# A change to a kernel

A Trainium2 kernel in raw Bass for eight cores. Each change is traced through the code before it is run; then its result is given, and at the end why.

## The inputs

From the reference program:

~~~python
D_MODEL = 1024
BATCH = 1
SEQ = 128
DEPTH = 1
DEC_BATCH = 1
DEC_SEQ = 1024
PAST_LEN = 256
GRID_W = 64
CHUNK = 128
EPS = 1e-6
N_DIR = 2
SSD_D_INNER = 1024
SSD_HEADDIM = 64
SSD_HEADS = SSD_D_INNER // SSD_HEADDIM
SSD_GROUPS = 4
SSD_STATE = 64
SSD_CONV = 3
SSD_CONV_CH = SSD_D_INNER + 2 * SSD_GROUPS * SSD_STATE
ML_HEADS = 8
ML_DV = 128
ML_DK = 64
ML_V_WIDTH = ML_HEADS * ML_DV
ML_QK_WIDTH = ML_HEADS * ML_DK
D_FF = 2816
FFN_CONV = 3
IN_SPLITS = (SSD_D_INNER, SSD_CONV_CH, N_DIR * SSD_HEADS, ML_QK_WIDTH, ML_QK_WIDTH, ML_V_WIDTH,
             ML_V_WIDTH, N_DIR * ML_HEADS, N_DIR * ML_HEADS, 2 * D_MODEL)
IN_COLS = sum(IN_SPLITS)
kernel_name = 'hybrid_ssd_mlstm_diffusion_step'
~~~

The reference program's inputs, by name, type and shape, before any split over the cores:

~~~text
x_prompt: float32 [1, 128, 1024]
x_sample: float32 [1, 1024, 1024]
state_ssd: float32 [1, 1, 2, 16, 64, 64]
state_mlstm_C: float32 [1, 1, 2, 8, 128, 64]
state_mlstm_n: float32 [1, 1, 2, 8, 64]
state_mlstm_m: float32 [1, 1, 2, 8]
c: float32 [1, 1024]
c_ctx: float32 [1024]
w_ada: float32 [1, 1024, 6144]
b_ada: float32 [1, 6144]
norm_mix: float32 [1, 1024]
w_in: float32 [1, 1024, 7744]
ssd_conv_w: float32 [1, 3, 1536]
ssd_conv_b: float32 [1, 1536]
ssd_dt_bias: float32 [1, 2, 16]
ssd_a_log: float32 [1, 2, 16]
ssd_d: float32 [1, 16]
ssd_norm: float32 [1, 1024]
w_o_ssd: float32 [1, 1024, 1024]
ml_i_bias: float32 [1, 2, 8]
ml_f_bias: float32 [1, 2, 8]
ml_norm: float32 [1, 1024]
w_o_ml: float32 [1, 1024, 1024]
w_out: float32 [1, 1024, 1024]
norm_ffn: float32 [1, 1024]
w_up: float32 [1, 1024, 5632]
ffn_conv_w: float32 [1, 3, 3, 2816]
ffn_conv_b: float32 [1, 2816]
w_down: float32 [1, 2816, 1024]
final_norm: float32 [1024]
~~~

## The kernel

This version passes the check below. Parts that the changes do not touch are left out, as marked.

~~~python
from contextlib import ExitStack
import numpy as np
import concourse.bass as bass
from concourse import mybir
F32 = mybir.dt.float32
F32R = mybir.dt.float32r
BF16 = mybir.dt.bfloat16
ACT = mybir.ActivationFunctionType
ALU = mybir.AluOpType
AX = mybir.AxisListType
CORES = 8
P = 128
D = 1024
KD = D // P
CTX = 128
LAT = 1024
GRID_W = 64
# ... lines 18 to 20 left out
OWN_L = OWN_R * GRID_W
WIN = OWN_L + 2 * GRID_W
OUTER = LAT - WIN
OWN_C = CTX // CORES
SEL = OWN_C + 2
# ... lines 26 to 28 left out
ALL = T + SEL + EDGE
# ... lines 30 to 32 left out
M = SEL + WIN
# ... lines 34 to 38 left out
NB = 3
AB = ALL // NB
# ... lines 41 to 43 left out
GROUP = 32
MH, DV, DK = 8, 128, 64
# ... lines 46 to 49 left out
FT = FF // P
# ... lines 51 to 63 left out
for _n, _w in (("ident", P), ("le", P), ("gt", P), ("ge", P), ("lt", P), ("ones", P), ("row127", P),
               ("row0", P), ("sign", 1), ("fwd", 1), ("bwd", 1), ("eps", 1), ("half0", 1), ("half1", 1), ("i16", 16),
               ("s8", 2), ("selp", SEL), ("le_sel", SEL), ("ge_sel", SEL), ("lone", 1), ("s36", SEL), ("before", NO), ("after", NO), ("seg_l", SEGS), ("seg_r", SEGS)):
# ... lines 67 to 71 left out
TX, TK, TQ, TZ, TO, TG = 1, 13, 17, 21, 29, 37
TC = TX + 10
NT = 53
SCAN_COLS = ((0, 0, W1), (1, O0, OUTER // 2), (2, O0 + OUTER // 2, OUTER // 2))
# ... lines 76 to 83 left out
RING, OUT_RING, XC_RING, K_RING, V_RING, UP_RING = 4, 3, 3, 3, 3, 4
O_RING = RING
STORED = {"m": 16 * 2, "ssd": 16 * 3, "ml": 16 * 4, "y": 16 * (4 + KD)}
def build(nc, a, o):
    scr = {
# ... lines 89 to 92 left out
        "gate": nc.dram_tensor("scr_gate", [2, P, KD, M], F32).ap(),
        "v": nc.dram_tensor("scr_v", [NA, P, D], F32).ap(),
    }
    with ExitStack() as ctx:
# ... lines 97 to 100 left out
        k["con"] = ctx.enter_context(nc.sbuf_tensor("con", [P, NCON], F32))
# ... lines 102 to 106 left out
        raw = ctx.enter_context(nc.sbuf_tensor("raw", [P, RING, KD, P], F32))
        flat = branch[:, :, :, :].rearrange("p a b c -> p (a b c)")
        early = {"u": flat[:, 0:3 * ALL].rearrange("p (r t) -> p r t", r=3),
                 "out": flat[:, 0:OUT_RING * T].rearrange("p (r t) -> p r t", r=OUT_RING),
                 "stored": [nc.alloc_semaphore(f"stored{i}") for i in range(OUT_RING)],
                 "xc": raw[:, :, :, :].rearrange("p a b c -> p (a b c)")[:, 0:XC_RING * 10 * C].rearrange(
                     "p (r i t) -> p r i t", r=XC_RING, i=10),
                 "xc_in": [nc.alloc_semaphore(f"xc_in{i}") for i in range(XC_RING)]}
        OPEN.clear()
        with ExitStack() as proj:
            cond = proj.enter_context(nc.sbuf_tensor("cond", [P, KD, GROUP], F32))
# ... lines 118 to 124 stand in the diff
        clear_sems(nc)
        ahead = {"raw": raw,
                 "gate": ctx.enter_context(nc.sbuf_tensor("gate_ml", [P, KD, M], F32)),
                 "raw_in": open_sems(nc, *[f"o_raw{i}" for i in range(O_RING)])}
        ahead["gate_in"], = open_sems(nc, "o_gate_ml")
        with ExitStack() as scan:
            ml = {"kc": scan.enter_context(nc.sbuf_tensor("kc", [P, K_RING, 4, C], F32)),
# ... lines 132 to 142 left out
        place = ctx.enter_context(nc.sbuf_tensor("place", [P, NFC], F32))
        up = {n: ctx.enter_context(nc.sbuf_tensor(f"{n}_u", [P, UP_RING, KD, P], dt)) for n, dt in
              (("raw", F32), ("wh", F32R), ("wl", F32R))}
        up["raw_in"] = open_sems(nc, *[f"u_raw{i}" for i in range(UP_RING)])
# ... lines 147 to 153 left out
def const(k, name, rows=slice(0, P), n=None, i=0):
    n = n or (P if CC[name] < 8 * P else 1)
    return k["con"][rows, CC[name] + i:CC[name] + i + n]
class Chain:
    def __init__(self, eng, sem):
        self.eng, self.sem, self.n = eng, sem, 0
# ... lines 160 to 162 left out
    def sync(self):
        self.eng.wait_ge(self.sem, self.n)
# ... lines 165 to 169 left out
    sems = [nc.alloc_semaphore(n) for n in names]
    OPEN.extend(sems)
    return sems
def clear_sems(nc, first=0):
    nc.clear_and_free_semaphores(OPEN[first:])
    nc.all_engine_barrier()
# ... lines 176 to 181 stand in the diff
        for bank, t0, n in cols:
            ins = pe.matmul(acc[:, bank, 0:n], w, act[:, kt, t0:t0 + n],
                            start=(kt == 0 and s), stop=(last_k and e))
    return ins
def ada_unit(pe, acc, cond, w, n):
    for kk in range(2):
        kt = 2 * (n % 4) + kk
        rows = slice(GROUP * (kt % 4), GROUP * (kt % 4 + 1))
        ins = pe.matmul(acc[rows, :], cond[:, kt, :], w[:, 4 * kk:4 * kk + 4, :], start=(kt < 4), stop=(kt >= 4),
                        skip_group_check=True)
    return ins
def ada_sum(pe, k, pmod, line, b):
    for j in range(4):
        ins = pe.matmul(pmod[:, 4 * b + j, :], line[:, j * P:(j + 1) * P], const(k, "s8", n=2), start=True, stop=True)
    return ins
def norm_mix(nc, a, k, cond, uh, ul, raw, raw_in, first, u):
# ... lines 198 to 206 stand in the diff
        ones = ctx.enter_context(nc.sbuf_tensor("ones_nm", [P, P], F32))
# ... lines 208 to 215 stand in the diff
            "mod_done", "cond_ready", "scl_ready", "xn_ready", "u_ready", "hi_done", "lo_s", "lo_v", "lo_p", "chain_nm")
        x_in = open_sems(nc, *[f"x_in{i}" for i in range(KD)])
        wa_in = open_sems(nc, *[f"wa_in{i}" for i in range(OWN_RING)])
        unit_done, line_ready, cond_zero, ones_ready = open_sems(
            nc, "unit_done", "line_ready", "cond_zero", "ones_ready")
        block = ctx.enter_context(nc.Block())
        UNITS = 16
        LINES = (0, 2, 1, 3)
        HALF = KD // 2
        def unit(j):
            return 4 * LINES[j // 4] + j % 4
        def low_u_done(eng, i):
            if i < HALF:
                eng.wait_ge(lo_s, i + 1)
            elif i % 2:
                eng.wait_ge(lo_p, (i - HALF) // 2 + 1)
            else:
                eng.wait_ge(lo_v, (i - HALF) // 2 + 1)
        def pmod_at(half, i):
            return pmod[:, half, 2 * i:2 * i + 2]
        PART = ((0, slice(0, S0 + SEL)), (1, slice(S0 + SEL, ALL)))
        def low_part(eng, i):
            eng.wait_ge(hi_done, i + 1)
            return eng.tensor_tensor(ul[:, i, :], u[:, i % 3, :], uh[:, i, :].bitcast(F32), ALU.subtract)
        @block.sync
        def _(sp):
            sp.dma_start(craw[:, :, :], a["cond"]).then_inc(cond_in, 16)
            for i in range(KD):
                sp.dma_start(x[:, i, :], a["xT"][:, i, :]).then_inc(x_in[i], 16)
            sp.dma_start(k["con"][:, :], a["consts"]).then_inc(con_in, 16)
            for j in range(UNITS):
                if j >= OWN_RING:
                    sp.wait_ge(unit_done, j - OWN_RING + 1)
# ... lines 249 to 260 stand in the diff
            act.wait_ge(cond_zero, 1)
            act.activation(cond[:, :, 0:2], craw[:, :, :], ACT.Silu).then_inc(cond_ready, 1)
            for i in range(KD):
                act.wait_ge(x_in[i], 16)
                if i >= 3:
                    act.wait_ge(*((ss_done, (i - 3) // 2 + 1) if (i - 3) % 2 else (sq_used, (i - 3) // 2 + 1)))
                act.activation(sq[:, i % 3, :], x[:, i, :], ACT.Square).then_inc(sq_ready, 1)
            act.wait_ge(ss_done, HALF)
            act.wait_ge(con_in, 16)
            act.activation(rstd[:, :].rearrange("p (b n) -> p b n", n=AB), ss, ACT.Ln, bias=const(k, "eps"), scale=1.0 / D).then_inc(log, 1)
            act.wait_ge(log, 1)
            act.activation(rstd[:, :], rstd[:, :], ACT.Exp, scale=-0.5).then_inc(rstd_ready, 1)
            def line_out(b):
                if b >= 2:
                    act.wait_ge(mod_done, b - 1)
                act.wait_ge(unit_done, 4 * b + 4)
                act.activation(line[:, b % 2, :], acc[:, b % 2, :], ACT.Copy).then_inc(line_ready, 1)
            def modulated_high(i):
                if i % HALF == 0:
                    act.wait_ge(scl_ready, 2 * (i // HALF) + 2)
                scaled = i < HALF
                act.wait_ge(u_ready if scaled else xn_ready, i % HALF + 1)
                for s, t in PART:
# ... lines 284 to 301 stand in the diff
            for p in range(HALF):
                pe.wait_ge(sq_used, p + 1)
                for bank in range(NB):
                    m = pe.matmul(ss[:, bank, :], ones[:, :], sq[:, (2 * p + 1) % 3, bank * AB:(bank + 1) * AB],
# ... lines 306 to 338 stand in the diff
            dve.memset(cond[:, :, :], 0.0).then_inc(cond_zero, 1)
            dve.memset(ones[:, :], 1.0).then_inc(ones_ready, 1)
            for p in range(HALF):
                dve.wait_ge(sq_ready, 2 * p + 2)
                pair = sq[:, (2 * p + 1) % 3, :]
                dve.tensor_tensor(pair, pair, sq[:, 2 * p % 3, :], ALU.add).then_inc(sq_used, 1)
            def modulation(half):
                dve.wait_ge(mod_done, 2 * half + 2)
                dve.wait_ge(par_in, 16)
                i0 = HALF * half
                for n0 in (i0, KD + i0):
                    src = pmod[:, half, 2 * n0:2 * (n0 + HALF)].rearrange("p (i s) -> p i s", s=2)
                    link.put(dve.tensor_tensor(k["mod"][:, n0:n0 + HALF, :], src,
                                               spread(col(k, "b_ada", n0, HALF).unsqueeze(2), [P, HALF, 2]), ALU.add))
                link.sync()
                for s in range(2):
                    dve.scalar_tensor_tensor(out=scl[:, i0:i0 + HALF, s], in0=k["mod"][:, KD + i0:KD + i0 + HALF, s],
                                             scalar=1.0, in1=col(k, "norm_mix", i0, HALF), op0=ALU.add,
                                             op1=ALU.mult).then_inc(scl_ready, 1)
                dve.wait_ge(scl_ready, 2 * half + 2)
            def scaled(i):
                if i >= 3:
                    low_u_done(dve, i - 3)
                for s, t in PART:
                    m = dve.scalar_tensor_tensor(out=u[:, i % 3, t], in0=x[:, i, t], scalar=scl[:, i, s:s + 1],
                                                 in1=rstd[:, t], op0=ALU.mult, op1=ALU.mult)
                m.then_inc(u_ready, 1)
            def shifted_low(i):
                dve.wait_ge(hi_done, i + 1)
                for s, t in PART:
                    m = dve.scalar_tensor_tensor(out=ul[:, i, t], in0=u[:, i % 3, t], scalar=k["mod"][:, i, s:s + 1],
                                                 in1=uh[:, i, t].bitcast(F32), op0=ALU.add, op1=ALU.subtract)
                m.then_inc(lo_s, 1)
            def modulated(i):
                dve.wait_ge(xn_ready, i - HALF + 1)
                low_u_done(dve, i - 3)
                for s, t in PART:
                    m = dve.tensor_scalar(u[:, i % 3, t], x[:, i, t], scl[:, i, s:s + 1], k["mod"][:, i, s:s + 1],
                                          ALU.mult, ALU.add)
                m.then_inc(u_ready, 1)
# ... lines 379 to 399 stand in the diff
            pool.wait_ge(rstd_ready, 1)
            for i in range(HALF, KD):
                pool.tensor_tensor(x[:, i, :], x[:, i, :], rstd[:, :], ALU.mult).then_inc(xn_ready, 1)
            for i in range(HALF + 1, KD, 2):
                pool.wait_ge(u_ready, i + 1)
                low_part(pool, i).then_inc(lo_p, 1)
            pool.wait_ge(lo_p, HALF // 2)
def schedule():
# ... lines 408 to 419 stand in the diff
def tile_cols(i):
    if TC <= i < TK:
        return QUERY_COLS
    return MIX_COLS if i >= TQ else SCAN_COLS
V_BLOCKS, V_WIDTH, V_PARTS = 2, 512, 4
def load_v(sp, a, raw, raw_in, m):
    b, p = m // V_PARTS, m % V_PARTS
    n = len(schedule()[0]) + m
    H = KD // V_PARTS
    sp.dma_start(raw[:, n % RING, :, :].rearrange("p a b -> p (a b)"),
                 a["w_in_v"][b][:, p * H:(p + 1) * H, :].rearrange("p k w -> p (k w)")).then_inc(raw_in[n % RING], 16)
# ... lines 431 to 444 stand in the diff
        ML = slice(32, 48)
        SSD = slice(0, 32)
        row = {n: ctx.enter_context(nc.sbuf_tensor("row_" + n, [48, T], F32)) for n in
               ("a", "b", "e", "u", "l", "sp")}
        row["w"] = ctx.enter_context(nc.sbuf_tensor("row_w", [48, OUTER], F32))
        row["x"] = row["g2"] = row["a"]
        row["d"], row["mf"], row["mb"] = row["b"], row["e"], row["u"]
        row["mm"] = row["l"][:, OUTER:T]
        counted = ctx.enter_context(nc.sbuf_tensor("g_counted", [48, OUTER], F32))
# ... lines 454 to 462 left out
        pg = ctx.enter_context(nc.psum_tensor("pg", [P, 512], F32))
        tok = pg[:, 0:NA * 48].rearrange("p (c r) -> p c r", c=NA)
        tok_m = modbank[:, 96:96 + NC * 16].rearrange("p (c r) -> p c r", c=NC)
        GATE_STEPS = {TQ + 1 + n: name for n, name in enumerate(("dt_ig", "dec", "ecum", "end", "dbc", "outer"))}
        G0 = min(GATE_STEPS)
        hi_done, lo_done, tile_done = first["hi"], first["lo"], first["done"]
        evac_done, mod_done, pad_zero, pad_ready, conv_done, ob_ready, chain, counted_in, v_done, v_used = open_sems(
            nc, "evac_done", "mod2_done", "pad_zero", "pad_ready", "conv_done", "ob_ready", "chain_pc", "counted_in",
            "v_done", "v_used")
        unit_done, line_ready = open_sems(nc, "ada_unit", "ada_line")
        chain_rows, ex, u1, ln_in, ln_out, a_exp, rows_done, tok_done, tok_out, ends_done, em_out = open_sems(
            nc, "chain_rows", "g_exp", "g_u1", "g_ln_in", "g_ln_out", "g_aexp", "rows_done", "g_tok_done",
            "g_tok_out", "g_ends_done", "g_em_out")
        block = ctx.enter_context(nc.Block())
        jobs, units = schedule()
# ... lines 478 to 484 stand in the diff
        V0 = NT - TX
        def v_acc(n):
            return acc[(n // 3 + NT) % 2][:, n % 3, :]
# ... lines 488 to 501 stand in the diff
                return
# ... lines 503 to 520 stand in the diff
                    sp.wait_ge(hi_done, j + 1)
                    sp.wait_ge(lo_done, j + 1)
                else:
                    sp.wait_ge(unit_done, j - 15)
                src = a["w_in_ch"][i] if kind == "w" else a["w_ada"][i]
                sp.dma_start(raw[:, n % RING, :, :], src).then_inc(raw_in[n % RING], 16)
            for n in range(VALL):
                sp.wait_ge(hi_done, NT + n - RING + 1)
                sp.wait_ge(lo_done, NT + n - RING + 1)
                load_v(sp, a, raw, raw_in, n)
            sp.wait_ge(hi_done, NT + VALL)
            sp.wait_ge(lo_done, NT + VALL)
# ... lines 533 to 541 left out
        def arrived(eng, job):
            n = slot[job] if job in slot else len(jobs) + job[1] - NT
            eng.wait_ge(raw_in[n % RING], 16 * (n // RING + 1))
            return raw[:, n % RING, :, :]
        @block.tensor
        def _(pe):
            idn, i16 = const(k, "ident", slice(0, 48), 48), k["con"][ML, CC["i16"]:CC["i16"] + 16]
            quarters = (slice(0, 16), slice(16, 32), slice(32, 40), slice(40, 48))
            def gate_step(i):
                name, n = GATE_STEPS[i], i - G0
                if n == 0:
                    pe.wait_ge(rows_done, 1)
                    pe.wait_ge(line_ready, 8)
# ... lines 555 to 562 left out
                if name in ("ecum", "end"):
                    masks, own = (("le", "ge"), "d") if name == "ecum" else (("gt", "lt"), "w")
                    for j, cols in enumerate(quarters):
                        pe.matmul(tok[:, 0:NC, cols], const(k, masks[j % 2]), g["dec"][:, :, cols], start=(j == 0),
                                  stop=False, skip_group_check=True)
                    for c in range(NC):
                        m = pe.matmul(tok[:, c, 32:48], row[own][ML, c * C:(c + 1) * C], i16, start=False,
                                      stop=(c == NC - 1), skip_group_check=True)
                if name == "dbc":
                    for j, cols in enumerate(quarters):
                        m = pe.matmul(tok[:, 0:NC, cols], const(k, ("row127", "row0")[j % 2]), g["ecum"][:, :, cols],
                                      start=(j == 0), stop=(j == 3), skip_group_check=True)
                if name == "outer":
                    for c in range(NO):
                        pe.transpose(tok[:, c, :], row["l"][:, c * C:(c + 1) * C], idn)
# ... lines 578 to 584 stand in the diff
                    if i >= 2:
                        pe.wait_ge(evac_done, i - 1)
                    hi, lo = weight_slot(i)
                    for kt in range(KD):
                        m = split_product(pe, acc[i % 2], hi[:, kt, :], lo[:, kt, :], uh, ul, kt,
                                          tile_cols(i), kt == KD - 1)
                    m.then_inc(tile_done, 1)
                    if i - 1 in ada_ends:
                        b = ada_ends[i - 1]
                        pe.wait_ge(line_ready, b - 3)
                        ada_sum(pe, k, pmod, line, b).then_inc(mod_done, 1)
                    if i in GATE_STEPS:
                        gate_step(i)
                else:
                    w = arrived(pe, ("ada", i))
                    if i % 4 == 0 and i > 16:
                        pe.wait_ge(line_ready, i // 4 - 4)
                    ada_unit(pe, pg[:, :], cond, w, i).then_inc(unit_done, 1)
            for n, (b, c) in enumerate(VJOBS):
                if n < 2 * 3:
                    pe.wait_ge(evac_done, NT - 1 + n // 3)
                else:
                    pe.wait_ge(ob_ready, V0 + n - 2 * 3 + 1)
                for kt in range(KD):
                    part = NT + V_PARTS * b + kt // H
                    if c == 0 and kt % H == 0:
                        pe.wait_ge(hi_done, part + 1)
                        pe.wait_ge(lo_done, part + 1)
                    vh, vl = (v_part(x)[:, kt % H, :] for x in weight_slot(part))
                    for q, (x, w) in enumerate(((uh, vh), (uh, vl), (ul, vh))):
# ... lines 615 to 620 left out
        def _(act):
            def high(i):
                w = arrived(act, ("w", i))
                slot_free(act, i)
                act.activation(weight_slot(i)[0], w, ACT.Copy).then_inc(hi_done, 1)
# ... lines 626 to 629 left out
            def silu(i):
# ... lines 631 to 633 left out
                w = Q if i >= TC else T
# ... lines 635 to 637 left out
            for i in range(NT):
                for n in weights_at(i):
                    high(n)
                if i - 1 in ada_ends:
                    b = ada_ends[i - 1]
                    act.wait_ge(unit_done, 4 * b - 12)
                    if b > 4:
                        act.wait_ge(mod_done, b - 4)
                    act.activation(line[:, :], pg[:, :], ACT.Copy).then_inc(line_ready, 1)
# ... lines 647 to 663 left out
                act.wait_ge(tile_done, i + 1)
                if i < TX:
                    for rows, dst in ((slice(0, 48), row["a"][:, :]), (slice(64, 80), row["b"][ML, :])):
                        for t, view in PARTS[:2]:
                            act.activation(dst[:, t], view(acc[i % 2])[rows], ACT.Copy)
                        t, view = PARTS[2]
                        m = act.activation(dst[:, t].rearrange("p (b n) -> p b n", b=2), view(acc[i % 2])[rows],
                                           ACT.Copy)
                    m.then_inc(evac_done, 1)
                elif i < TK:
# ... lines 674 to 678 left out
                    act.activation(pad_c[:, i % 2, 1:1 + CTX], ctx_view(acc[i % 2]), ACT.Copy).then_inc(pad_ready, 1)
# ... lines 680 to 728 left out
        def _(dve):
            link = Chain(dve, chain)
            def low(i):
                w = arrived(dve, ("w", i))
                dve.wait_ge(hi_done, i + 1)
                hi, lo = weight_slot(i)
                dve.tensor_tensor(lo, w, hi.bitcast(F32), ALU.subtract).then_inc(lo_done, 1)
            def conv(i):
# ... lines 737 to 741 left out
                first, last, before, after = xl[:, :, 1], xl[:, :, GRID_W], xl[:, :, 0], xl[:, :, GRID_W + 1]
# ... lines 743 to 763 left out
            def gate_rows():
# ... lines 765 to 793 left out
                fw, bw = const(k, "fwd", ML), const(k, "bwd", ML)
# ... lines 795 to 881 left out
            dve.wait_ge(mod_done, 8)
# ... lines 883 to 917 left out
def ssd(nc, a, k, g, scr, o, branch, ml, early):
    with ExitStack() as ctx:
        x = ctx.enter_context(nc.sbuf_tensor("x_tok", [P, NC, D], F32))
        b = ctx.enter_context(nc.sbuf_tensor("b_tok", [P, NC, SG * SN], F32))
        snap = ctx.enter_context(nc.sbuf_tensor("snap", [P, NC - 1, 512], F32))
        sf = ctx.enter_context(nc.sbuf_tensor("sf", [P, 2, 512], F32))
# ... lines 924 to 956 left out
def ssd_states(nc, a, k, g, scr, o, x, b, snap, sf, f, early):
    with ExitStack() as ctx:
# ... lines 959 to 1048 left out
        def _(pool):
# ... lines 1050 to 1065 left out
            for s in range(OUT_RING):
                pool.wait_ge(early["stored"][s], 16 * len(range(s, NT - TX + V_BLOCKS * NA, OUT_RING)))
        @block.vector
        def _(dve):
# ... lines 1070 to 1091 left out
            first, last = sf[:, 1, :], snap[:, NC - 2, :]
# ... lines 1093 to 1109 left out
def ssd_forward(nc, a, k, g, scr, x, b, snap, sf, f, branch, ml):
    with ExitStack() as ctx:
# ... lines 1112 to 1119 left out
        after = ctx.enter_context(nc.sbuf_tensor("after_s", [P, P], F32R))
# ... lines 1121 to 1189 left out
        def _(pe):
# ... lines 1191 to 1214 left out
            for u in range(STEPS):
                c, r = u // SG, u % SG
                if u < U:
                    if r % 2 == 0:
# ... lines 1219 to 1223 left out
                        else:
# ... lines 1225 to 1227 left out
                            for d in range(2):
                                s = sf[:, c % 2, :] if d == 0 else snap[:, c - 1, :]
                                for gp in range(2):
                                    gh = v % 2
                                    m = pe.matmul(fb[:, d, gp * 256:gp * 256 + 256], cm[:, c % 2, gp, gh, :],
                                                  s[:, gh * 256:gh * 256 + 256], start=True, stop=True,
                                                  skip_group_check=True)
# ... lines 1235 to 1316 left out
        def _(dve):
            link = Chain(dve, chain)
            dve.wait_ge(split_hi, 1)
            dve.tensor_tensor(dl[:, :, :], g["dec"][:, :, 0:SH], dh[:, :, :].bitcast(F32),
                              ALU.subtract).then_inc(split_lo, 1)
# ... lines 1322 to 1429 left out
def mlstm(nc, a, k, g, scr, o, branch, ml, ahead):
    with ExitStack() as ctx:
        kt = ctx.enter_context(nc.sbuf_tensor("k_tok", [P, NC, MH * DK], F32))
        snap = ctx.enter_context(nc.sbuf_tensor("snap_c", [P, NC - 1, 4, DV1], F32))
        cf = ctx.enter_context(nc.sbuf_tensor("cf", [P, 2, 4, DV1], F32))
# ... lines 1435 to 1443 left out
def mlstm_states(nc, a, k, g, scr, o, ml, kt, snap, cf, f):
    with ExitStack() as ctx:
# ... lines 1446 to 1546 left out
        def _(dve):
# ... lines 1548 to 1564 left out
            first, last = cf[:, 1, :, :], snap[:, NC - 2, :, :]
# ... lines 1566 to 1576 left out
def mlstm_forward(nc, a, k, g, scr, v, kt, snap, cf, f, branch, ahead):
    with ExitStack() as ctx:
# ... lines 1579 to 1585 left out
        after = ctx.enter_context(nc.sbuf_tensor("after", [P, 2, P], F32R))
# ... lines 1587 to 1594 left out
        ss = ctx.enter_context(nc.sbuf_tensor("ss_m", [P, 2, MH], F32))
# ... lines 1596 to 1619 left out
        ML = slice(32, 48)
# ... lines 1621 to 1633 left out
        def _(sp):
# ... lines 1635 to 1638 left out
            for i in range(O_RING):
                sp.dma_start(ahead["raw"][:, i, :, :], a["w_o"][i]).then_inc(ahead["raw_in"][i], 16)
# ... lines 1641 to 1674 left out
        def _(pe):
# ... lines 1676 to 1684 left out
            pe.matmul(misc[0:SEL, 64:80], const(k, "selp", n=SEL), g["em"][:, 0, :], start=True, stop=True,
                      skip_group_check=True).then_inc(pick_done, 1)
# ... lines 1687 to 1696 left out
            for w in range(U + 7):
                c, r = w // 4, w % 4
                if w < U:
# ... lines 1700 to 1727 left out
                    if c == 0:
                        pe.matmul(arg[:, w % 2, :, 0:nq], const(k, "ones"), nms[:, heads, :], start=False, stop=False,
                                  skip_group_check=True)
# ... lines 1731 to 1733 left out
                    pe.matmul(arg[:, w % 2, :, 0:nq], negi[:, :], mk[:, d, :, :] if c else mks[:, d, :, :], start=False,
                              stop=True, skip_group_check=True).then_inc(arg_done, 1)
                if 1 <= w <= U:
# ... lines 1737 to 1743 left out
                    for j in range(2):
# ... lines 1745 to 1747 left out
                        for i in range(2):
# ... lines 1749 to 1753 left out
                            if cn >= 1:
                                pe.wait_ge(snap_ready, 1)
                                st = cf[:, cn % 2, h // 2, :] if d == 0 else snap[:, cn - 1, h // 2, :]
                                m = pe.matmul(dst, qw[:, d, h % 2, h // 2, :], st, start=False, stop=True,
                                              skip_group_check=True)
# ... lines 1759 to 1781 left out
        def _(act):
# ... lines 1783 to 1798 left out
            for w in range(U + 7):
# ... lines 1800 to 1832 left out
                if r == 3 and 1 <= c <= NC:
# ... lines 1834 to 1838 left out
                    act.activation(ss[rows, cc % 2, :], ss[rows, cc % 2, :], ACT.Exp, scale=-0.5).then_inc(rs_done, 1)
        @block.vector
        def _(dve):
            link = Chain(dve, chain)
            dve.wait_ge(split_hi, 1)
            dve.tensor_tensor(fl[:, :, :], g["dec"][:, :, 32:48], fh[:, :, :].bitcast(F32),
                              ALU.subtract).then_inc(split_lo, 1)
# ... lines 1846 to 1949 left out
def out_proj(nc, a, k, h, rstd, place, branch, ahead, up, scr):
    with ExitStack() as ctx:
        NT3, WS = 3 * KD, 3
        raw, raw_in, gate_ml, gate_in = ahead["raw"], ahead["raw_in"], ahead["gate"], ahead["gate_in"]
        wh = ctx.enter_context(nc.sbuf_tensor("wh_o", [P, WS, KD, P], F32R))
        wl = ctx.enter_context(nc.sbuf_tensor("wl_o", [P, WS, KD, P], F32R))
        ah = ctx.enter_context(nc.sbuf_tensor("a_hi", [P, 2, KD, M], F32R))
        al = ctx.enter_context(nc.sbuf_tensor("a_lo", [P, 2, KD, M], F32R))
# ... lines 1958 to 1965 left out
        acc = ctx.enter_context(nc.psum_tensor("acc_o", [P, 4, 512], F32))
        ss = ctx.enter_context(nc.psum_tensor("ss_o", [P, 2, 512], F32))
        w_hi, w_lo, a_hi, a_lo, tile_done, out_done, chain, place_in, x_in, gate_s_in = open_sems(
# ... lines 1969 to 1974 left out
        h_ready, sqh_ready, ss_done, log, rstd_ready = open_sems(
# ... lines 1976 to 1979 left out
        def low_done(eng, i):
            eng.wait_ge(lo_pool if i % 2 else w_lo, i // 2 + 1)
        def low(eng, i):
            eng.wait_ge(w_hi, i + 1)
            eng.tensor_tensor(wl[:, i % WS, :, :], raw[:, i % O_RING, :, :], wh[:, i % WS, :, :].bitcast(F32),
                              ALU.subtract).then_inc(lo_pool if i % 2 else w_lo, 1)
# ... lines 1986 to 1991 left out
        def _(sp):
            for i in range(O_RING, NT3):
                low_done(sp, i - O_RING)
                sp.dma_start(raw[:, i % O_RING, :, :], a["w_o"][i]).then_inc(raw_in[i % O_RING], 16)
                if i >= NT3 - UP_RING:
                    j = i - NT3 + UP_RING
                    sp.dma_start(up["raw"][:, j, :, :], a["w_up"][j]).then_inc(up["raw_in"][j], 16)
# ... lines 1999 to 2022 left out
        def _(act):
            def weight(i):
                act.wait_ge(raw_in[i % O_RING], 16 * (i // O_RING + 1))
                if i >= WS:
                    act.wait_ge(tile_done, i - WS + 1)
                act.activation(wh[:, i % WS, :, :], raw[:, i % O_RING, :, :], ACT.Copy).then_inc(w_hi, 1)
            def moved_first(q):
                act.wait_ge(tile_done, KD)
# ... lines 2031 to 2054 left out
            for i in range(NT3):
# ... lines 2056 to 2075 left out
                if NT3 - UP_RING <= i < NT3 - 1:
                    j = i - NT3 + UP_RING
                    act.wait_ge(up["raw_in"][j], 16)
                    act.activation(up["wh"][:, j, :, :], up["raw"][:, j, :, :], ACT.Copy).then_inc(up["w_hi"], 1)
# ... lines 2080 to 2083 left out
            act.wait_ge(rstd_ready, 1)
        @block.tensor
        def _(pe):
            LAG = 3
            def square_sum(q):
                pe.wait_ge(sqh_ready, q + 1)
                return pe.matmul(ss[:, 1, 0:M], const(k, "ones"), sq_h[:, q, :], start=(q == 0), stop=(q == KD - 1),
                                 skip_group_check=True)
            for i in range(NT3):
# ... lines 2093 to 2103 left out
                m.then_inc(tile_done, 1)
# ... lines 2105 to 2115 left out
        def _(dve):
            link = Chain(dve, chain)
            def operand_step(gi, q):
                dve.wait_ge(a_hi, gi * KD + q + 1)
                hi = ah[:, gi % 2, q, :].bitcast(F32)
# ... lines 2121 to 2146 left out
            for i in range(NT3):
# ... lines 2148 to 2162 left out
                if NT3 - UP_RING <= i < NT3 - 1:
                    j = i - NT3 + UP_RING
                    dve.wait_ge(up["w_hi"], j + 1)
                    dve.tensor_tensor(up["wl"][:, j, :, :], up["raw"][:, j, :, :], up["wh"][:, j, :, :].bitcast(F32),
                                      ALU.subtract).then_inc(up["w_lo"], 1)
# ... lines 2168 to 2171 left out
                dve.wait_ge(tile_done, i + 1)
# ... lines 2173 to 2201 left out
def ffn(nc, a, k, h, rstd, place, up_, o):
    with ExitStack() as ctx:
        NU, WR, DR, YR, LAG, READY = 2 * FT, UP_RING, 3, 3, 1, UP_RING - 1
        PER_BANK = 3
        raw, raw_in = up_["raw"], up_["raw_in"]
        wh, wl, w_hi, w_lo = (up_[n] for n in ("wh", "wl", "w_hi", "w_lo"))
# ... lines 2208 to 2210 left out
        dr = ctx.enter_context(nc.sbuf_tensor("raw_d", [P, DR, D], F32))
# ... lines 2212 to 2223 left out
        uacc = ctx.enter_context(nc.psum_tensor("uacc", [P, 4, 512], F32))
# ... lines 2225 to 2227 left out
        d_tok, c_tok, ss = dr[:, 0, :], dr[0:2 * SEL, 1, :], uacc[:, 3, :]
# ... lines 2229 to 2234 left out
        sq_ready, ss_done, log, rstd_ready, y_ready, v_half, d_out_a, d_out_v, turned = open_sems(
# ... lines 2236 to 2240 left out
        def own(yf):
# ... lines 2242 to 2247 left out
        def _(sp):
            for i in range(NU):
                if i >= UP_RING:
                    sp.wait_ge(w_lo, i - UP_RING + 1)
                    sp.dma_start(raw[:, i % UP_RING, :, :], a["w_up"][i]).then_inc(raw_in[i % UP_RING], 16)
# ... lines 2253 to 2262 left out
        def _(pe):
            def up_step(i, kt):
# ... lines 2265 to 2271 left out
                else:
# ... lines 2273 to 2275 left out
                    m = pe.matmul(dst[:, 0:OWN], l_, u[:, kt, 0, OWN0:M], start=False, stop=last,
                                  skip_group_check=True)
# ... lines 2278 to 2287 left out
            def down(f):
# ... lines 2289 to 2292 left out
                g_, first, last = f % YR, f == 0, f == FT - 1
# ... lines 2294 to 2315 left out
            for i in range(KD):
# ... lines 2317 to 2319 left out
                pe.matmul(down_place(i)[:, OWN_L:OWN], c_tok[:, cols], const(k, "s36", slice(0, 2 * SEL), SEL),
                          start=True, stop=True, skip_group_check=True).then_inc(turned, 1)
# ... lines 2322 to 2326 left out
        def _(act):
            def high(i):
                act.wait_ge(raw_in[i % UP_RING], 16 * (i // UP_RING + 1))
                if i >= WR:
                    act.wait_ge(up_done, i - WR + 1)
                act.activation(wh[:, i % WR, :, :], raw[:, i % UP_RING, :, :], ACT.Copy).then_inc(w_hi, 1)
# ... lines 2333 to 2396 left out
            act.activation(rstd_y[:, :], ss[:, 0:OWN], ACT.Ln, bias=const(k, "eps"), scale=1.0 / D).then_inc(log, 1)
            act.wait_ge(log, 1)
            act.activation(rstd_y[:, :], rstd_y[:, :], ACT.Exp, scale=-0.5).then_inc(rstd_ready, 1)
        @block.vector
        def _(dve):
            link = Chain(dve, chain)
            def scaled(i):
                if i >= 3:
                    dve.wait_ge(u_lo, i - 2)
                for s, t in ((0, CONTEXT), (1, LATENT)):
                    link.put(dve.scalar_tensor_tensor(out=xn[:, i % 3, t], in0=h[:, i, t],
                                                      scalar=k["scl2"][:, i, s:s + 1], in1=rstd[:, t], op0=ALU.mult,
                                                      op1=ALU.mult))
                link.sync()
                dve.scalar_tensor_tensor(out=xn[:, i % 3, CONTEXT], in0=place[:, FC["exists"]:FC["exists"] + SEL],
                                         scalar=shift(i, 0), in1=xn[:, i % 3, CONTEXT], op0=ALU.mult,
                                         op1=ALU.add).then_inc(xn_ready, 1)
            def low_u(i):
# ... lines 2415 to 2418 left out
                dve.tensor_tensor(u[:, i, 1, CONTEXT], xn[:, i % 3, CONTEXT], u[:, i, 0, CONTEXT].bitcast(F32),
                                  ALU.subtract).then_inc(u_lo, 1)
# ... lines 2421 to 2432 left out
            def low(i):
                dve.wait_ge(w_hi, i + 1)
                dve.tensor_tensor(wl[:, i % WR, :, :], raw[:, i % UP_RING, :, :], wh[:, i % WR, :, :].bitcast(F32),
                                  ALU.subtract).then_inc(w_lo, 1)
            def low_down(f):
                dve.wait_ge(d_hi, f + 1)
                dve.tensor_tensor(dl[:, f % DR, :], dr[:, f % DR, :], dh[:, f % DR, :].bitcast(F32),
                                  ALU.subtract).then_inc(d_lo, 1)
# ... lines 2441 to 2480 left out
            dve.wait_ge(rstd_ready, 1)
# ... lines 2482 to 2531 left out
    after = np.arange(OUTER) < LAT - WIN - w0
# ... lines 2533 to 2557 left out
def lay_out(i):
# ... lines 2559 to 2608 left out
    for core in range(CORES):
# ... lines 2610 to 2612 left out
        t0 = OWN_L * core
# ... lines 2614 to 2616 left out
        own = {"xT": x, "x_ffn": by_channel(x_ffn), "consts": con, "counted": counted, "place": place}
# ... lines 2618 to 2638 left out
~~~

## The check

Each version is built for the chip and then run in the instruction-level simulator with its race detector on. The run must end, and the outputs must be finite and agree with the reference within bounds. A version can fail by a data race, a semaphore race, a deadlock, NaN or inf, wrong values, a read of memory that it has not written, or a refusal by the build. The simulator fills memory that was never written with NaN and refuses most reads of bytes that still belong to an earlier tile.

## Change 1, to the kernel above

~~~diff
--- before.py
+++ after.py
@@ -118,7 +118,9 @@
             uh = proj.enter_context(nc.sbuf_tensor("uh", [P, KD, ALL], F32R))
             ul = proj.enter_context(nc.sbuf_tensor("ul", [P, KD, ALL], F32R))
             raw_in = open_sems(nc, *[f"raw_in{i}" for i in range(RING)])
-            first = {"acc": proj.enter_context(nc.psum_tensor("acc0", [P, 3, 512], F32))}
+            first = {"acc": [proj.enter_context(nc.psum_tensor(f"acc{i}", [P, 3, 512], F32)) for i in range(2)],
+                     "wh": proj.enter_context(nc.sbuf_tensor("wh", [P, FIRST + 1, KD, P], F32R)),
+                     "wl": proj.enter_context(nc.sbuf_tensor("wl", [P, FIRST + 1, KD, P], F32R))}
             first["hi"], first["lo"], first["done"] = open_sems(nc, "w_hi_done", "w_lo_done", "tile_done")
             norm_mix(nc, a, k, cond, uh, ul, raw, raw_in, first, early["u"])
             project(nc, a, k, g, cond, uh, ul, raw, raw_in, first, scr, o, early)
@@ -176,6 +178,7 @@
     del OPEN[first:]
 def spread(x, shape):
     return x.to_broadcast(shape)
+FIRST = 2
 def split_product(pe, acc, wh, wl, ah, al, kt, cols, last_k):
     ins = None
     for w, act, s, e in ((wh, ah, True, False), (wh, al, False, False), (wl, ah, False, True)):
@@ -198,9 +201,9 @@
     with ExitStack() as ctx:
         OWN_RING = 6
         x = ctx.enter_context(nc.sbuf_tensor("x", [P, KD, ALL], F32))
-        own = ctx.enter_context(nc.sbuf_tensor("wa", [P, OWN_RING - RING + 1, KD, P], F32))
-        wa = [raw[:, n, :, :] for n in range(1, RING)] + [own[:, n, :, :] for n in range(OWN_RING - RING + 1)]
-        fw = ctx.enter_context(nc.sbuf_tensor("first_w", [P, 2, KD, P], F32R))
+        own = ctx.enter_context(nc.sbuf_tensor("wa", [P, OWN_RING - RING + FIRST, KD, P], F32))
+        wa = [raw[:, n, :, :] for n in range(FIRST, RING)] + [own[:, n, :, :] for n in range(OWN_RING - RING + FIRST)]
+        wh, wl = first["wh"], first["wl"]
         line = ctx.enter_context(nc.sbuf_tensor("mod_line", [P, 2, 512], F32))
         sq = u
         rstd = ctx.enter_context(nc.sbuf_tensor("rstd", [P, ALL], F32))
@@ -208,8 +211,8 @@
         scl = ctx.enter_context(nc.sbuf_tensor("scl", [P, KD, 2], F32))
         craw = ctx.enter_context(nc.sbuf_tensor("craw", [P, KD, 2], F32))
         acc = ctx.enter_context(nc.psum_tensor("ada", [P, 2, 512], F32))
-        ss = first["acc"][:, :, 0:AB]
-        pmod = ctx.enter_context(nc.psum_tensor("pmod", [P, 2, 512], F32))
+        ss = first["acc"][0][:, :, 0:AB]
+        pmod = first["acc"][1][:, 1:3, 512 - 32:512]
         (par_in, con_in, cond_in, sq_ready, sq_used, ss_done, log, rstd_ready, mod_done, cond_ready,
          scl_ready, xn_ready, u_ready, hi_done, lo_s, lo_v, lo_p, chain) = open_sems(
             nc, "par_in", "con_in", "cond_in", "sq_ready", "sq_used", "ss_done", "log", "rstd_ready",
@@ -249,12 +252,17 @@
                 sp.dma_start(wa[j % OWN_RING], a["w_ada"][unit(j)]).then_inc(wa_in[j % OWN_RING], 16)
                 if j == 2:
                     sp.dma_start(k["par"][:, :], a["params"]).then_inc(par_in, 16)
-                if j == UNITS // 2 + 1:
-                    sp.dma_start(raw[:, 0, :, :], first_load(a, 0)).then_inc(raw_in[0], 16)
-            for n in range(1, RING):
-                last = max(j for j in range(UNITS) if j % OWN_RING == n - 1)
+                if j in (5, UNITS // 2 - 1):
+                    n = 0 if j == 5 else 1
+                    sp.dma_start(raw[:, n, :, :], first_load(a, n)).then_inc(raw_in[n], 16)
+            for n in range(FIRST, RING):
+                last = max(j for j in range(UNITS) if j % OWN_RING == n - FIRST)
                 sp.wait_ge(unit_done, last + 1)
                 sp.dma_start(raw[:, n, :, :], first_load(a, n)).then_inc(raw_in[n], 16)
+                if n == FIRST:
+                    sp.wait_ge(first["hi"], 1)
+                    sp.wait_ge(first["lo"], 1)
+                    sp.dma_start(raw[:, 0, :, :], first_load(a, RING)).then_inc(raw_in[0], 16)
         @block.scalar
         def _(act):
             act.wait_ge(cond_in, 16)
@@ -284,18 +292,22 @@
                     m = act.activation(uh[:, i, t], (u[:, i % 3, t] if scaled else x[:, i, t]), ACT.Identity,
                                        bias=k["mod"][:, i, s:s + 1], scale=1.0 if scaled else scl[:, i, s:s + 1])
                 m.then_inc(hi_done, 1)
-            for b in range(2):
-                line_out(b)
-            for i in range(2):
+            def weight_high(i):
+                n = weight_at(i)
+                act.wait_ge(raw_in[n % RING], 16 * (n // RING + 1))
+                act.activation(wh[:, i, :, :], raw[:, n % RING, :, :], ACT.Copy).then_inc(first["hi"], 1)
+            line_out(0)
+            weight_high(0)
+            line_out(1)
+            modulated_high(0)
+            weight_high(1)
+            for i in range(1, HALF):
                 modulated_high(i)
-            act.wait_ge(raw_in[0], 16)
-            act.activation(fw[:, 0, :, :], raw[:, 0, :, :], ACT.Copy).then_inc(first["hi"], 1)
-            for i in range(2, HALF):
-                modulated_high(i)
-            for b in range(2, UNITS // 4):
-                line_out(b)
+                if i >= HALF - 2:
+                    line_out(i)
             for i in range(HALF, KD):
                 modulated_high(i)
+            weight_high(2)
         @block.tensor
         def _(pe):
             pe.wait_ge(ones_ready, 1)
@@ -306,33 +318,60 @@
                                   start=(p == 0), stop=(p == HALF - 1))
                 m.then_inc(ss_done, 1)
             pe.wait_ge(cond_ready, 1)
-            def first_tile(kt):
-                if kt == 0:
-                    pe.wait_ge(first["hi"], 1)
-                    pe.wait_ge(first["lo"], 1)
-                    pe.wait_ge(rstd_ready, 1)
-                pe.wait_ge(hi_done, kt + 1)
-                low_u_done(pe, kt)
-                return split_product(pe, first["acc"], fw[:, 0, kt, :], fw[:, 1, kt, :], uh, ul, kt, SCAN_COLS,
-                                     kt == KD - 1)
-            for j in range(UNITS):
+            def unit_step(j):
                 b = j // 4
                 if j % 4 == 0 and b >= 2:
                     pe.wait_ge(line_ready, b - 1)
                 pe.wait_ge(wa_in[j % OWN_RING], 16 * (j // OWN_RING + 1))
-                m = ada_unit(pe, acc[:, b % 2, :], cond, wa[j % OWN_RING], j)
-                m.then_inc(unit_done, 1)
-                if j % 4 == 0 and b or j == UNITS - 1:
-                    bs = b if j == UNITS - 1 else b - 1
-                    pe.wait_ge(line_ready, bs + 1)
-                    pe.wait_ge(con_in, 16)
-                    for n in range(4):
-                        m = pe.matmul(pmod_at(bs // 2, 4 * LINES[bs] + n), line[:, bs % 2, n * P:(n + 1) * P],
-                                      const(k, "s8", n=2), start=True, stop=True)
-                    m.then_inc(mod_done, 1)
-            for kt in range(KD):
-                m = first_tile(kt)
-            m.then_inc(first["done"], 1)
+                ada_unit(pe, acc[:, b % 2, :], cond, wa[j % OWN_RING], j).then_inc(unit_done, 1)
+            def sum_step(b):
+                pe.wait_ge(line_ready, b + 1)
+                pe.wait_ge(con_in, 16)
+                for n in range(4):
+                    m = pe.matmul(pmod_at(b // 2, 4 * LINES[b] + n), line[:, b % 2, n * P:(n + 1) * P],
+                                  const(k, "s8", n=2), start=True, stop=True, skip_group_check=True)
+                m.then_inc(mod_done, 1)
+            def dense(kt, i):
+                if kt == 0:
+                    pe.wait_ge(first["hi"], i + 1)
+                    pe.wait_ge(first["lo"], i + 1)
+                    pe.wait_ge(rstd_ready, 1)
+                pe.wait_ge(hi_done, kt + 1)
+                low_u_done(pe, kt)
+                m = None
+                for w, x, s, e in ((wh, uh, True, False), (wl, uh, False, False), (wh, ul, False, True)):
+                    for bank, t0, n in SCAN_COLS:
+                        m = pe.matmul(first["acc"][i][:, bank, 0:n], w[:, i, kt, :], x[:, kt, t0:t0 + n],
+                                      start=(kt == 0 and s), stop=(kt == KD - 1 and e), skip_group_check=True)
+                if kt == KD - 1:
+                    m.then_inc(first["done"], 1)
+            for j in range(4):
+                unit_step(j)
+            for j in range(4, 8):
+                unit_step(j)
+                if j == 4:
+                    sum_step(0)
+            sum_step(1)
+            dense(0, 0)
+            dense(0, 1)
+            unit_step(8)
+            unit_step(9)
+            dense(1, 0)
+            dense(1, 1)
+            for j in range(10, 14):
+                unit_step(j)
+            dense(2, 0)
+            unit_step(14)
+            unit_step(15)
+            dense(2, 1)
+            sum_step(2)
+            sum_step(3)
+            for kt in (3, 4):
+                for i in range(2):
+                    dense(kt, i)
+            for i in range(2):
+                for kt in range(5, KD):
+                    dense(kt, i)
         @block.vector
         def _(dve):
             link = Chain(dve, chain)
@@ -379,21 +418,26 @@
                 if i % 2 == 0:
                     dve.wait_ge(u_ready, i + 1)
                     low_part(dve, i).then_inc(lo_v, 1)
+            def weight_low(i):
+                dve.wait_ge(first["hi"], i + 1)
+                dve.tensor_tensor(wl[:, i, :, :], raw[:, weight_at(i) % RING, :, :], wh[:, i, :, :].bitcast(F32),
+                                  ALU.subtract).then_inc(first["lo"], 1)
+            weight_low(0)
             modulation(0)
             dve.wait_ge(rstd_ready, 1)
             scaled(0)
             scaled(1)
-            dve.wait_ge(first["hi"], 1)
-            dve.tensor_tensor(fw[:, 1, :, :], raw[:, 0, :, :], fw[:, 0, :, :].bitcast(F32),
-                              ALU.subtract).then_inc(first["lo"], 1)
+            shifted_low(0)
+            weight_low(1)
             scaled(2)
-            for i in range(HALF):
+            for i in range(1, HALF):
                 shifted_low(i)
-                if i + 3 < HALF:
-                    scaled(i + 3)
+                if i + 2 < HALF:
+                    scaled(i + 2)
             modulation(1)
             for i in range(HALF, KD):
                 modulated(i)
+            weight_low(2)
             dve.wait_ge(lo_v, HALF // 2)
         @block.gpsimd
         def _(pool):
@@ -408,12 +452,14 @@
     jobs, units, n = [], {i: [] for i in range(NT)}, 16
     for i in range(NT):
         jobs.append(("w", i))
-        for _ in range(2 if i <= TC or TK <= i < TQ else 0):
-            if n < 48:
-                units[i].append(n)
-                jobs.append(("ada", n))
-                n += 1
+        for _ in range(2 if 1 <= i < TQ else 0):
+            units[i].append(n)
+            jobs.append(("ada", n))
+            n += 1
+    assert n == 48
     return jobs, units
+def weight_at(i):
+    return schedule()[0].index(("w", i))
 def first_load(a, n):
     kind, i = schedule()[0][n]
     return a["w_in_ch" if kind == "w" else "w_ada"][i]
@@ -431,14 +477,12 @@
 def project(nc, a, k, g, cond, uh, ul, raw, raw_in, first, scr, o, early):
     with ExitStack() as ctx:
         ORING, ob, stored = OUT_RING, early["out"], early["stored"]
-        wh = ctx.enter_context(nc.sbuf_tensor("wh", [P, 2, KD, P], F32R))
-        wl = ctx.enter_context(nc.sbuf_tensor("wl", [P, 2, KD, P], F32R))
+        wh4 = ctx.enter_context(nc.sbuf_tensor("wh4", [P, KD, P], F32R))
+        wl4 = ctx.enter_context(nc.sbuf_tensor("wl4", [P, KD, P], F32R))
         pad_c = ctx.enter_context(nc.sbuf_tensor("pad_c", [P, 2, CTX + 2], F32))
         pad_l = ctx.enter_context(nc.sbuf_tensor("pad_l", [P, 2, SEGS, GRID_W + 2], F32))
         cv = ctx.enter_context(nc.sbuf_tensor("cv", [P, 2, T], F32))
-        acc = [first["acc"], ctx.enter_context(nc.psum_tensor("acc1", [P, 3, 512], F32))]
-        ah = ctx.enter_context(nc.sbuf_tensor("ada_h", [P, 2, KD, P], F32R))
-        al = ctx.enter_context(nc.sbuf_tensor("ada_l", [P, 2, KD, P], F32R))
+        acc = first["acc"]
         line = ctx.enter_context(nc.sbuf_tensor("mod_line2", [P, 512], F32))
         modbank = ctx.enter_context(nc.psum_tensor("pmod2", [P, 512], F32))
         pmod = modbank[:, 0:96].rearrange("p (i s) -> p i s", s=2)
@@ -478,7 +522,7 @@
         ada_ends = {i: n // 4 for i in range(NT) for n in units[i] if n % 4 == 3}
         slot = {job: n for n, job in enumerate(jobs)}
         outs = [i for i in range(NT) if i >= TX]
-        ADA_FREE, SLOTS = 18, 4
+        SLOTS = 4
         VJOBS = [(b, c) for b in range(V_BLOCKS) for c in range(NA)]
         VALL = V_BLOCKS * V_PARTS
         H = KD // V_PARTS
@@ -488,14 +532,12 @@
         def v_part(x):
             return x.rearrange("p a b -> p (a b)").rearrange("p (k w) -> p k w", w=V_WIDTH)
         def weight_slot(i):
-            n = (i - ADA_FREE) % SLOTS
-            if i >= ADA_FREE and n >= 2:
-                return ah[:, n - 2], al[:, n - 2]
-            return wh[:, n % 2], wl[:, n % 2]
+            n = i % SLOTS
+            if n > FIRST:
+                return wh4[:, :, :], wl4[:, :, :]
+            return first["wh"][:, n], first["wl"][:, n]
         def weights_at(i):
-            if i < ADA_FREE + 2:
-                return [i + 1]
-            return [n for n in ([i + 1, i + 2] if i == ADA_FREE + 2 else [i + 2]) if n < NT + V_PARTS]
+            return [i + 2] if FIRST < i + 2 < NT + V_PARTS else []
         def slot_free(eng, i):
             if i == NT + VALL - 1:
                 eng.wait_ge(v_done, NA)
@@ -503,18 +545,15 @@
             if i >= NT + V_PARTS:
                 eng.wait_ge(v_used, i - NT - V_PARTS + 1)
                 return
-            if i >= ADA_FREE + 2:
-                eng.wait_ge(unit_done, 32)
-            last = i - 4 if i >= ADA_FREE + 4 else i - 2
-            if last >= 0:
-                eng.wait_ge(tile_done, last + 1)
+            if i >= SLOTS:
+                eng.wait_ge(tile_done, i - SLOTS + 1)
         def out_slot(i):
             return (i - TX) % ORING, (i - TX) // ORING
         @block.sync
         def _(sp):
             sp.dma_start(counted[:, :], a["counted"]).then_inc(counted_in, 16)
             for n, (kind, i) in enumerate(jobs):
-                if n < RING:
+                if n <= RING:
                     continue
                 was, j = jobs[n - RING]
                 if was == "w":
@@ -578,7 +617,7 @@
                     m = pe.matmul(tok[:, NO, :], const(k, "ones", slice(0, 48)), diag[:, :], start=True, stop=True,
                                   skip_group_check=True)
                 m.then_inc(tok_done, 1)
-            for kind, i in jobs[1:]:
+            for kind, i in jobs[FIRST:]:
                 if kind == "w":
                     pe.wait_ge(hi_done, i + 1)
                     pe.wait_ge(lo_done, i + 1)
~~~

### Trace

1. The hunks, in order.
- `build`: `first["acc"]` becomes two 3-bank PSUM tensors. `wh`/`wl` with 3 slots of 4 KiB move into the `proj` scope.
- `FIRST = 2` is added.
- `norm_mix` buffers: `own` has 4 slots, `wa` is raw[2], raw[3] and own[0..3]. `fw` is gone. `ss` is acc0, and `pmod` is acc1 banks 1 and 2, columns 480 to 511.
- SP: loads of raw[0] at j=5 and raw[1] at j=7, then raw[2], a second raw[0], and raw[3].
- ACT: `weight_high(0..2)`, with `line_out` moved.
- PE: `unit_step`, `sum_step` and `dense` interleave for tiles 0 and 1.
- DVE: `weight_low(0..2)` and reordered `scaled`/`shifted_low`.
- `schedule`: two units behind each tile 1 to 16; `weight_at` is new.
- `project`: `wh4`/`wl4`, four weight slots, look-ahead of two tiles, SP skips n<=4, PE starts at `jobs[2:]`.

2. Space. PSUM in `norm_mix` is 3+3 banks for acc and 2 for `ada`, so 8. In `project` it is 6 plus `modbank` and `pg`, so 8. It fits. For SBUF, `project` had 32 KiB of weight slots and has 24+8 = 32 KiB now. `norm_mix` grows by 20 KiB, but several allocations are left out, so no total can be formed.

3. The job list. i=0 gives w0 at index 0. Then w1 is 1, ada16 is 2, ada17 is 3, w2 is 4, ada18 is 5, ada19 is 6, w3 is 7, ada20 is 8, ada21 is 9, w4 is 10, ada22 is 11, ada23 is 12, w5 is 13. Tiles 1 to 16 carry 32 units, so `assert n == 48` holds. `weight_at(2)` is 4, in raw slot 0, and `first_load(a, RING)` is w2. They agree.

4. Raw slots in `norm_mix`. raw[2] holds units 0, 6 and 12; SP waits `unit_done` 13. raw[3] holds 1, 7 and 13; SP waits 14. The second raw[0] load waits `first["hi"]` and `first["lo"]` at 1, so both readers are finished and `raw_in[0]` has passed 16. `weight_high(2)` waits 32. This closes.

5. Can `norm_mix` lock up? PE does units 0 to 7 and sums 0 and 1, which need only `line_out(0)` and `line_out(1)`; between them ACT does `weight_high(0)`, loaded at j=5 without a unit wait. `dense(0,0)` waits hi/lo 1 and `dense(0,1)` waits 2, plus `lo_s` 1. DVE does weight_low(0), modulation(0), scaled(0), scaled(1), shifted_low(0), weight_low(1); ACT gives modulated_high(0) and weight_high(1) with no unit beyond 7. `line_out(2)` needs unit 12 of the count, given before `dense(2,0)`. `line_out(3)` needs 16, given before `dense(2,1)`. `modulation(1)` needs `mod_done` 4, after both sums. No cycle appears.

6. The u ring. `scaled(3)` reuses slot 0 after `low_u_done(dve, 0)`, and shifted_low(0) itself waited `hi_done` 1. Slots 1 and 2 are reused by `modulated` with the same wait. This closes.

7. `pmod` inside acc1. In these two banks `dense` writes columns 0 to 383 (OUTER // 2 = 384), so bytes are disjoint. What about the written-bits? `sum_step(2)` and `sum_step(3)` write `pmod[:, 1]`, bank 2 of acc1, with `start=True`. They stand between `dense(2,1)` and `dense(3,1)`. The Trainium skill's PSUM page says such a matmul clears the bits of the whole 2 KiB bank over the quadrants written, here all four. `dense(3,1)` on bank 2 has start False, so it overwrites, and the sums of kt 0 to 2 are lost. Tile 1 would be wrong in its last 384 columns. This is a certain value fault if the run ends.

8. Readers of that bank. `modulation(0)` reads bank 1 before `lo_s` reaches 1, which `dense(0,1)` awaits, so that is ordered. `modulation(1)` reads bank 2 after `mod_done` 4, while `dense(3,1)` waits only `hi_done` 4 and `lo_s` 4, both met without `modulation(1)`. Nothing orders the two. Nine matmuls of `dense(3,0)` come between, against two small DVE reads, so an actual overlap in time is unlikely. It is a possible bank conflict, dependent on how the detector counts disjoint columns.

9. Weight slots in `project`. `weight_slot(i)` is i % 4; `slot_free` waits `tile_done` i-3 for i>=4, the tile that last used the slot. Tiles 0 to 2 are filled earlier; ACT at i=1 does `high(3)`. Slot reuse closes.

10. The look-ahead against the raw ring of four, in ACT's order. Each trip begins `for n in weights_at(i): high(n)`, and only then `if i - 1 in ada_ends:` with the copy that increments `line_ready`.
- Trip 1: `high(3)`, job 7, slot 3. SP needs jobs[3]=ada17, `unit_done` 2. PE's first jobs give it.
- Trip 2: `high(4)`, job 10, slot 2. SP needs jobs[6]=ada19, `unit_done` 4. PE runs w2 (hi/lo 3 present, `evac_done` 1 from trip 0), then ada18 and ada19. Met.
- Trip 3: `high(5)`, job 13, slot 1, wait `raw_in[1] >= 64`. Before issuing n=13, SP looks at jobs[9]=ada21 and does `sp.wait_ge(unit_done, j - 15)`, that is 6.

11. Can PE reach unit 21 first? ada19 is in `units[2]`, so `ada_ends[2] = 4`. After tile 3, PE has `i - 1 in ada_ends` and does `pe.wait_ge(line_ready, b - 3)`, a wait for 1. Even past that, ada20 has `i % 4 == 0 and i > 16` and waits `line_ready` 20//4-4 = 1. The first increment of `line_ready` in `project` is ACT's copy in trip 3, placed behind `high(5)`.

12. The cycle: ACT waits for w5 in raw slot 1; SP waits for unit 21 to free the slot; PE waits for `line_ready` 1; that increment stands behind ACT's wait. Could it be escaped? ACT's program issues the copy only after `arrived` passes, and the semaphore is opened afresh in `project`. In the old schedule the look-ahead was one: trip 2 asked for w3 at index 9, which needed only jobs[5]=ada19, the unit that fills the line itself. So the old order ran free. The new one does not.

13. Remaining places. SP skips n<=4, all already loaded; PE's `jobs[FIRST:]` begins with ada16, in slot 2, loaded. V parts 53 and 54 come through `weights_at`; those from 57 on wait `v_used`, except the last, which waits `v_done`. These close.

14. Ranking. The circular wait in `project` is certain on every schedule and stops the run before outputs are compared, so the cleared bits of step 7 would not be reported. The unordered bank access of step 8 comes earlier but is only possible. The forecast is a deadlock at ACT's trip 3 of `project`.

Verdict before the run: it deadlocks (chance of passing: 2 in 100).

### Result

The version failed with a data race.

~~~text
PsumBankConflict: PSUM bank conflict (core 0): DVE READ(acc1) and the earlier PE WRITE(acc1) both use PSUM bank 5, partitions 0-31, and nothing orders them: the earlier instruction is PE instruction #132 and engine DVE is only synchronized with PE instructions through #114.
Prior Instruction I-358 :  PE Matmult out=[dt.float32@acc1_set+1024:[[1536, 128], [1, 384]]] in=[dt.float32r@ul_set+4308:[[9384, 128], [1, 384]], dt.float32r@wh_set+1408:[[3072, 128], [1, 128]]] start_tensor_calc=False stop_tensor_calc=False tile_size=(128, 128) tile_position=(0, 0) 
Current Instruction I-495 : DVE TensorTensor wait:S[par_in]>=16 out=[dt.float32@mod_set+8:[[96, 128], [1, 8]]] in=[dt.float32@acc1_set+1512:[[1536, 128], [1, 8]], dt.float32@par_set+12:[[360, 128], [1, 4], [0, 2]]] op=AluOpType.add  update:S[chain_nm]++1
~~~

## Trying a fix

Step 8 found it: PE #132 is `dense(3, 1)`, `modulation(1)` reads acc1+1512, and DVE knows PE through #114. Half 1 needs a bank without later matmuls, which also cures step 7: `ada` bank 0, drained at `line_ready` 3. Step 12's cycle needs its copy before `high`.

~~~diff
--- before.py
+++ after.py
@@ -213,5 +213,5 @@
         acc = ctx.enter_context(nc.psum_tensor("ada", [P, 2, 512], F32))
         ss = first["acc"][0][:, :, 0:AB]
-        pmod = first["acc"][1][:, 1:3, 512 - 32:512]
+        pmod = (first["acc"][1][:, 1, 512 - 32:512], acc[:, 0, 0:32])
         (par_in, con_in, cond_in, sq_ready, sq_used, ss_done, log, rstd_ready, mod_done, cond_ready,
          scl_ready, xn_ready, u_ready, hi_done, lo_s, lo_v, lo_p, chain) = open_sems(
@@ -236,5 +236,5 @@
                 eng.wait_ge(lo_v, (i - HALF) // 2 + 1)
         def pmod_at(half, i):
-            return pmod[:, half, 2 * i:2 * i + 2]
+            return pmod[half][:, 2 * i:2 * i + 2]
         PART = ((0, slice(0, S0 + SEL)), (1, slice(S0 + SEL, ALL)))
         def low_part(eng, i):
@@ -387,5 +387,5 @@
                 i0 = HALF * half
                 for n0 in (i0, KD + i0):
-                    src = pmod[:, half, 2 * n0:2 * (n0 + HALF)].rearrange("p (i s) -> p i s", s=2)
+                    src = pmod[half][:, 2 * n0:2 * (n0 + HALF)].rearrange("p (i s) -> p i s", s=2)
                     link.put(dve.tensor_tensor(k["mod"][:, n0:n0 + HALF, :], src,
                                                spread(col(k, "b_ada", n0, HALF).unsqueeze(2), [P, HALF, 2]), ALU.add))
@@ -676,6 +676,4 @@
             act.activation(ac[SSD, :], col(k, "a_log", rows=SSD), ACT.Exp).then_inc(a_exp, 1)
             for i in range(NT):
-                for n in weights_at(i):
-                    high(n)
                 if i - 1 in ada_ends:
                     b = ada_ends[i - 1]
@@ -684,4 +682,6 @@
                         act.wait_ge(mod_done, b - 4)
                     act.activation(line[:, :], pg[:, :], ACT.Copy).then_inc(line_ready, 1)
+                for n in weights_at(i):
+                    high(n)
                 if i == TX + 1:
                     act.wait_ge(ex, 1)
~~~

Sums 2 and 3 write `ada` bank 0 after its last copy, and `mod_done` 4 orders the DVE read; no `dense` touches it, so tile 1 keeps its bits. In trip 3 the copy needs only unit 19, then units 20 and 21 free the slot for w5; later trips repeat this. No space is added. The main risk is a wait in the left-out ACT or DVE lines of `project`. Chance of passing: 85 in 100.

The patched version passed the check.

The run confirms that the five hunks together pass; none was run alone, and the patched version was not run on a chip. It cures the conflict: half 1 of `pmod` lies in `ada` bank 0, which no `dense` writes. Half 0 stays in `acc1`, read before `lo_s` 1. The swap puts `high(i + 2)` behind the copy of that trip. The lost sums and the cycle were never reported by a run.

## Why change 1 failed

The deciding rule, in the message and in the PSUM page of the Trainium skill, is that two engines on one bank and quadrant need an order even at disjoint columns. Before the change `pmod` had banks of its own, so no tile's matmul shared one with the DVE reads of `modulation`.

A chip is exposed to the collision, though an overlap in time is unlikely and was not run. The same placement also certainly spoils sums there: `start=True` in `sum_step(2)` clears the bits of tile 1's bank.

The trace in hindsight. Step 14 went wrong. It ranked the pair of step 8 below the deadlock as "only possible". Step 8 had correctly found "Nothing orders the two", then weighed it by duration: "an actual overlap in time is unlikely". It also left open "how the detector counts disjoint columns". The check looks for missing order, not overlap in time, and the PSUM page already says that disjoint columns of one bank still collide. The missing order therefore fails in `norm_mix`, before `project` begins.

Step 7's cleared bits follow from the code and the PSUM page (not run). Moving half 1 of `pmod` out of `acc1` removes them.

The cycle of steps 10 to 12 also recounts correctly and is likely real (not run alone). The patched version lacks it: the copy of trip 3 waits for `unit_done` 4 and stands before `high(5)`, so PE can reach units 20 and 21.

To carry over. When a small PSUM result moves into spare columns of an accumulator's bank, check every read of it for an order against the next matmul into that bank, and check its `start=True` against the open group. A missing order counts as a failure of this check however far apart in time the two accesses seem.
